# A change to a kernel

A Trainium2 kernel in Tile for eight cores. Each change is traced through the code before it is run; then its result is given, and at the end why.

## The inputs

From the reference program:

~~~python
D_MODEL = 1024
BATCH = 1
SEQ = 512
DEPTH = 1
CHUNK = 64
N_META = 16
HEAD_DIM = 64
N_Q_HEADS = 8
N_KV_HEADS = 2
Q_PER_KV = N_Q_HEADS // N_KV_HEADS
ATTN_WIDTH = N_Q_HEADS * HEAD_DIM
KV_WIDTH = N_KV_HEADS * HEAD_DIM
WINDOW = 128
WINDOW_CHUNKS = WINDOW // CHUNK
LRU_WIDTH = D_MODEL // 2
LRU_BLOCKS = 8
LRU_BLOCK = LRU_WIDTH // LRU_BLOCKS
CONV_WIDTH = 4
LRU_C = 8.0
MIX_WIDTH = ATTN_WIDTH + LRU_WIDTH
IN_WIDTH = ATTN_WIDTH + 2 * KV_WIDTH + 2 * LRU_WIDTH
D_FF = 2816
EPS = 1e-6
ATTN_SCALE = HEAD_DIM ** -0.5
NEG_INF = -1e30
kernel_name = "hymba_rglru_swa_sink_macaron"
_drawn_inputs = setup_float32
def setup_float32(seed: int = 0) -> dict:
    key = jax.random.key(0)
    ks = jax.random.split(key, 26)
    f32 = jnp.float32
    def nrm(k, shape, scale):
        return jax.random.normal(k, shape, f32) * scale
    def gain(k, shape):
        return 1.0 + 0.05 * jax.random.normal(k, shape, f32)
    a0 = jax.random.uniform(ks[14], (DEPTH, LRU_WIDTH), f32, minval=0.9, maxval=0.999)
    sig = a0 ** (1.0 / LRU_C)
    lru_lambda = jnp.log(sig) - jnp.log1p(-sig)
    return {
        "x": nrm(ks[0], (BATCH, SEQ, D_MODEL), 1.0),
        "meta_tokens": nrm(ks[1], (N_META, D_MODEL), 1.0),
        "ffn1_norm": gain(ks[2], (DEPTH, D_MODEL)),
        "ffn1_w_gate": nrm(ks[3], (DEPTH, D_MODEL, D_FF), D_MODEL ** -0.5),
        "ffn1_w_up": nrm(ks[4], (DEPTH, D_MODEL, D_FF), D_MODEL ** -0.5),
        "ffn1_w_down": nrm(ks[5], (DEPTH, D_FF, D_MODEL), D_FF ** -0.5),
        "mix_norm": gain(ks[6], (DEPTH, D_MODEL)),
        "w_in": nrm(ks[7], (DEPTH, D_MODEL, IN_WIDTH), D_MODEL ** -0.5),
        "attn_sinks": nrm(ks[8], (DEPTH, N_Q_HEADS), 1.0),
        "conv_w": nrm(ks[9], (DEPTH, CONV_WIDTH, LRU_WIDTH), CONV_WIDTH ** -0.5),
        "conv_b": nrm(ks[10], (DEPTH, LRU_WIDTH), 0.02),
        "lru_wa": nrm(ks[11], (DEPTH, LRU_BLOCKS, LRU_BLOCK, LRU_BLOCK), LRU_BLOCK ** -0.5),
        "lru_ba": nrm(ks[12], (DEPTH, LRU_BLOCKS, LRU_BLOCK), 0.02),
        "lru_wx": nrm(ks[13], (DEPTH, LRU_BLOCKS, LRU_BLOCK, LRU_BLOCK), LRU_BLOCK ** -0.5),
        "lru_bx": nrm(ks[15], (DEPTH, LRU_BLOCKS, LRU_BLOCK), 0.02),
        "lru_lambda": lru_lambda,
        "attn_out_norm": gain(ks[16], (DEPTH, ATTN_WIDTH)),
        "lru_out_norm": gain(ks[17], (DEPTH, LRU_WIDTH)),
        "w_out": nrm(ks[18], (DEPTH, MIX_WIDTH, D_MODEL), MIX_WIDTH ** -0.5),
        "ffn2_norm": gain(ks[19], (DEPTH, D_MODEL)),
        "ffn2_w_gate": nrm(ks[20], (DEPTH, D_MODEL, D_FF), D_MODEL ** -0.5),
        "ffn2_w_up": nrm(ks[21], (DEPTH, D_MODEL, D_FF), D_MODEL ** -0.5),
        "ffn2_w_down": nrm(ks[22], (DEPTH, D_FF, D_MODEL), D_FF ** -0.5),
        "final_norm": gain(ks[23], (D_MODEL,)),
    }
def setup_float32(seed=0):
    import zlib
    import numpy as np
    out = dict(_drawn_inputs(seed))
    spreads = {}
    factors = {'attn_sinks': 8.0, 'lru_ba': 8.0, 'lru_bx': 8.0, 'ffn2_norm': 3.917}
    for name, (base, spread) in spreads.items():
        noise = np.random.default_rng([zlib.crc32(name.encode()), seed]).standard_normal(out[name].shape)
        drawn = base * np.exp(spread * noise) if base else spread * noise
        out[name] = __import__('jax').numpy.asarray(drawn.astype(out[name].dtype))
    for name, factor in factors.items():
        out[name] = (out[name] * factor).astype(out[name].dtype)
    return out
def setup_inputs():
    return {k: jnp.asarray(v).astype(jnp.bfloat16) for k, v in setup_float32(0).items()}
~~~

## The kernel

This version passes the check below. Parts that the changes do not touch are left out, as marked.

~~~python
import math
from concourse import mybir
import concourse.bass as bass
from concourse.masks import make_identity
BF = mybir.dt.bfloat16
F = mybir.dt.float32
A = mybir.AluOpType
AF = mybir.ActivationFunctionType
AX = mybir.AxisListType
G8 = [list(range(8))]
EPS = 1e-6
FS = (128, 128, 96)
HW = (272, 256)
LN_EXP = "natural_log_exp_and_others"
def input_shard_spec():
    C = ("core_a", "core_b", "hbm")
    return {
        "ffn1_w_gate": (None, None, C),
        "ffn1_w_up": (None, None, C),
        "ffn1_w_down": (None, C, None),
        "ffn2_w_gate": (None, None, C),
        "ffn2_w_up": (None, None, C),
        "ffn2_w_down": (None, C, None),
    }
def kernel(tc, ins, outs):
    nc = tc.nc
    out = outs[0]
    V, S, P, T, Q = nc.vector, nc.scalar, nc.gpsimd, nc.tensor, nc.sync
    x, meta = ins["x"], ins["meta_tokens"]
    with tc.sbuf_pool(name="sb", bufs=1) as sb, \
# ... lines 31 to 33 left out
        with tc.manual_schedule():
            def bank(name, dt=F, n=512):
                return pp.tile([128, n], dt, name=name, tag="b")
            def dep(a, b, why="order"):
                tc.add_manual_dep(a.ins, b.ins.name, mybir.DependencyInfo(mybir.DependencyClass.Sync, mybir.DependencyReason.DATA), reason=why)
            bigs = []
            def big(out_, in_, after=None):
                i = Q.dma_start(out=out_, in_=in_)
                if len(bigs) >= 3:
                    dep(i, bigs[-3])
                if after is not None:
                    dep(i, after)
                bigs.append(i)
                return i
            S.preload_act_table_set(LN_EXP)
            zer = sb.tile([128, 180], BF, name="zer")
            V.memset(zer[:], 0.0)
            ones = sb.tile([128, 128], BF, name="ones")
            V.memset(ones[:], 1.0)
            hA_ = ph.tile([128, 512], F, name="hA", tag="hA")
            hB_ = ph.tile([128, 512], F, name="hB", tag="hB")
            hT = [t[:, 0:332].rearrange("p (c r) -> p c r", c=4) for t in (hA_, hB_)]
            def hcol(c):
                return hT[c // 4][:, c % 4, :]
            def warm2(n):
                t = bank("wm")
                for _ in range(n):
                    T.matmul(t[:, 0:180], ones[:], zer[:], start=True, stop=True)
            def warm(n, fresh=False, after=None):
                for k in range(n):
                    m = T.matmul(hA_[:, 332:512], ones[:], zer[:], start=fresh, stop=fresh, skip_group_check=True)
                    if after is not None and k == 0:
                        dep(m, after)
            xn = [sb.tile([128, 2, 1024], BF, name=f"xn{i}", tag=f"u{i}") for i in range(2)]
            xb = {3: xn[0][:, 0, :], 2: xn[0][:, 1, :], 1: xn[1][:, 0, :], 0: xn[1][:, 1, :]}
            xv = x[0, :, :].rearrange("(s b t) d -> b s t d", s=8, b=4)
            mn = sb.tile([16, 1024], BF, name="mn")
            par = sb.tile([52, 128], BF, name="par")
            wg1 = sb.tile([128, 8, 352], BF, name="wg1", tag="wg")
            wu1 = sb.tile([128, 8, 352], BF, name="wu1", tag="wu")
            wd1 = sb.tile([128, 3, 1024], BF, name="wd1", tag="wd1")
            Q.dma_start(out=xb[3], in_=xv[3])
            Q.dma_start(out=xb[2], in_=xv[2])
            S.dma_start(out=mn[:], in_=meta[:, :])
            S.dma_start(out=par[0:8, :], in_=ins["ffn1_norm"][0, :].rearrange("(r p) -> r p", p=128))
            for w_, nm_ in ((wg1, "ffn1_w_gate"), (wu1, "ffn1_w_up")):
                for i in range(2):
                    Q.dma_start(out=w_[:, 4 * i:4 * i + 4, :],
                                in_=ins[nm_][0, 512 * i:512 * i + 512, :].rearrange("(k p) f -> p k f", p=128))
            Q.dma_start(out=xb[1], in_=xv[1])
            Q.dma_start(out=xb[0], in_=xv[0])
            Q.dma_start(out=wd1[:, 0:2, :], in_=ins["ffn1_w_down"][0, 0:256, :].rearrange("(k p) f -> p k f", p=128))
            Q.dma_start(out=wd1[0:96, 2, :], in_=ins["ffn1_w_down"][0, 256:352, :])
            ident = sb.tile([128, 128], BF, name="ident")
            make_identity(nc, ident[:])
            epst = sb.tile([128, 1], F, name="epst")
            V.memset(epst[:], EPS)
            ssx = sb.tile([128, 5], F, name="ssx")
            V.memset(ssx[:], 0.0)
            tiny = sb.tile([128, 1], F, name="tiny")
            V.memset(tiny[:], -1.2e-7)
            den = sb.tile([128, 4], F, name="den")
            ssf = sb.tile([128, 2], F, name="ssf")
            sel16 = sb.tile([128, 16], BF, name="sel16")
            self_ = sb.tile([128, 16], F, name="self_")
            V.tensor_reduce(out=self_[:], in_=ident[:].rearrange("p (r m) -> p m r", r=8), axis=AX.X, op=A.add)
            V.tensor_scalar(out=sel16[:], in0=self_[:], scalar1=0.5, scalar2=None, op0=A.mult)
            selB = sb.tile([128, 2, 32], BF, name="selB")
            V.memset(selB[:], 0.0)
            for b in range(2):
                V.tensor_copy(out=selB[:, b, 16 * b:16 * b + 16], in_=sel16[:])
            gsel = sb.tile([128, 4, 32], F, name="gsel")
            gself = sb.tile([128, 32], F, name="gself")
            V.tensor_reduce(out=gself[:], in_=ident[:].rearrange("p (q m) -> p m q", q=4), axis=AX.X, op=A.add)
            V.tensor_copy(out=gsel[:], in_=gself[:].unsqueeze(1).to_broadcast([128, 4, 32]))
            id2 = sb.tile([128, 64], BF, name="id2")
            V.tensor_tensor(out=id2[:], in0=ident[:, 0:64], in1=ident[:, 64:128], op=A.add)
            sel3 = sb.tile([24, 3], BF, name="sel3")
            sel3f = sb.tile([24, 3], F, name="sel3f")
            V.tensor_reduce(out=sel3f[:], in_=ident[0:24, 0:24].rearrange("p (r m) -> p m r", r=8), axis=AX.X, op=A.add)
            V.tensor_scalar(out=sel3[:], in0=sel3f[:], scalar1=0.5, scalar2=None, op0=A.mult)
            ind = sb.tile([4, 332], BF, name="ind")
            V.tensor_copy(out=ind[:].rearrange("p (b r) -> p b r", b=4), in_=ident[0:4, 0:4].unsqueeze(2).to_broadcast([4, 4, 83]))
            V.memset(den[:], 0.0)
            V.memset(ssf[:], 0.0)
            xl = sb.tile([120, 1024], BF, name="xl")
            P.memset(xl[64:96, :], 0.0)
            qb = sb.tile([128, 4, 128], BF, name="qb")
            P.memset(qb[:], 0.0)
            xt = sb.tile([128, 4, 86], BF, name="xt")
            P.memset(xt[:, :, 0:3], 0.0)
            b0 = sb.tile([128, 4, 64], F, name="b0")
            P.memset(b0[:], 0.0)
            d0 = sb.tile([128, 4, 9], F, name="d0")
# ... lines 128 to 135 left out
            rx = sb.tile([128, 5], F, name="rx")
            xnT = sb.tile([128, 8, 528], BF, name="xnT")
            g1 = sb.tile([128, 8], F, name="g1")
            def sumsq(col, src, n, eng):
                junk = wk.tile([128, 1024], BF, name="junk", bufs=2)
                if eng is S:
                    S.activation(out=junk[0:n], in_=src, func=AF.Square, accum_out=ssx[0:n, col:col + 1])
                else:
                    V.scalar_tensor_tensor(out=junk[0:n], in0=src, scalar=1.0, in1=src, op0=A.mult, op1=A.mult,
                                           accum_out=ssx[0:n, col:col + 1])
            def rstd(c0, c1):
                S.activation(out=rx[:, c0:c1], in_=ssx[:, c0:c1], func=AF.Ln, bias=epst[:], scale=1.0 / 1024)
                S.activation(out=rx[:, c0:c1], in_=rx[:, c0:c1], func=AF.Exp, scale=-0.5)
            def diag(col, n):
                dg = wk.tile([128, 128], BF, name="dg", bufs=5)
                V.tensor_scalar(out=dg[0:n, 0:n], in0=ident[0:n, 0:n], scalar1=rx[0:n, col:col + 1], scalar2=None, op0=A.mult)
                return dg
            def xmm(b, dg):
                ts = []
                for h in range(2):
                    t = bank("xt")
                    for c in range(4):
                        T.matmul(t[:, 128 * c:128 * c + 128], xb[b][:, 512 * h + 128 * c:512 * h + 128 * c + 128], dg[:],
                                 start=(c == 0), stop=(c == 3))
                    ts.append(t)
                return ts
            def xev(b, ts, h):
                c0 = 16 + 128 * (3 - b)
                t = ts[h]
                if h == 0:
                    V.tensor_tensor(out=xnT[:, 0:4, c0:c0 + 128], in0=t[:].rearrange("p (c r) -> p c r", c=4),
                                    in1=g1[:, 0:4].unsqueeze(2).to_broadcast([128, 4, 128]), op=A.mult)
                else:
                    for c in range(4):
                        S.activation(out=xnT[:, 4 + c, c0:c0 + 128], in_=t[:, 128 * c:128 * c + 128], func=AF.Copy,
                                     scale=g1[:, 4 + c:5 + c])
            warm(28, True)
            pg = bank("pg", BF, 64)
            T.transpose(pg[:, 0:8], par[0:8, :], ident[0:8, 0:8])
            sumsq(0, xb[3], 128, S)
            rstd(0, 1)
            d3 = wk.tile([128, 128], BF, name="dg", bufs=5)
            S.activation(out=d3[:], in_=ident[:], func=AF.Copy, scale=rx[:, 0:1])
            sumsq(1, mn[:], 16, V)
            V.tensor_copy(out=g1[:], in_=pg[:, 0:8])
            sumsq(2, xb[2], 128, V)
            rstd(1, 3)
            t3 = xmm(3, d3)
            warm(12, True)
            xev(3, t3, 0)
            dm, d2 = diag(1, 16), diag(2, 128)
# ... lines 187 to 191 left out
            V.tensor_tensor(out=xnT[:, :, 0:16], in0=tm[:, 0:128].rearrange("p (c r) -> p c r", c=8),
                            in1=g1[:].unsqueeze(2).to_broadcast([128, 8, 16]), op=A.mult)
            xev(2, t2, 0)
            xev(2, t2, 1)
            sumsq(3, xb[1], 128, S)
            sumsq(4, xb[0], 128, V)
            rstd(3, 5)
            d1_, d0_ = diag(3, 128), diag(4, 128)
            pid = V.partition_id()
            mtab = sb.tile([128, 8], BF, name="mtab")
            V.memset(mtab[:], 0.0)
            V.memset(mtab[:, 0:1], -1e30 / 128)
            mrow = sb.tile([128, 128], BF, name="mrow")
            V.memset(mrow[:], 1.0)
            msel = sb.tile([128, 1], F, name="msel")
            V.tensor_copy(out=msel[:], in_=mtab[:, bass.ds(pid, 1)])
            V.tensor_scalar(out=mrow[:], in0=mrow[:], scalar1=msel[:], scalar2=None, op0=A.mult)
            rsel = sb.tile([120, 83], BF, name="rsel")
            V.memset(rsel[:], 0.0)
# ... lines 211 to 213 left out
            wqs = [sb.tile([128, 4, 512], BF, name=f"wqs{i}", tag=f"u{i}") for i in range(2)]
            wr = sb.tile([128, 8, 1280], BF, name="wr")
# ... lines 216 to 225 left out
            cb = sb.tile([4, 128], BF, name="cb")
            ba = sb.tile([4, 128], BF, name="ba")
            bx = sb.tile([4, 128], BF, name="bx")
# ... lines 229 to 231 left out
            wab = sb.tile([128, 4, 128], BF, name="wab")
            wxb = sb.tile([128, 4, 128], BF, name="wxb")
# ... lines 234 to 239 left out
            snk_b = sb.tile([128, 4], BF, name="snk_b")
            for h in range(2):
                P.dma_start(out=snk_b[64 * h:64 * h + 64, :], in_=ins["attn_sinks"][0, 4 * h:4 * h + 4].partition_broadcast(64))
            gfin = sb.tile([128, 256], BF, name="gfin")
            for q in range(4):
                P.dma_start(out=gfin[32 * q:32 * q + 32, :], in_=ins["final_norm"][256 * q:256 * q + 256].partition_broadcast(32))
            act1 = sb.tile([128, 3, 528], BF, name="act1")
            actm = sb.tile([128, 3, 40], BF, name="actm")
            pm = sb.tile([40, 1024], BF, name="pm")
            pb = [sb.tile([128, 1024], BF, name=f"pb{b}", tag=f"pb{b}") for b in range(4)]
            rm = sb.tile([128, 1024], BF, name="rm")
            rh = sb.tile([24, 1024], BF, name="rh")
            rb = [sb.tile([128, 1024], BF, name=f"rb{b}", tag=f"rb{b}") for b in range(4)]
            def mm_half(w_, ts, mv, width):
                for k in range(8):
                    for f in range(3):
                        n = FS[f]
                        T.matmul(ts[f][0:n, 0:width], w_[:, k, 128 * f:128 * f + n], mv(k), start=(k == 0), stop=(k == 7),
                                 skip_group_check=True)
            def glu(f, gs, us, dst, width):
                n = FS[f]
                sg = wk.tile([128, 272], F, name="sg")
                S.activation(out=sg[0:n, 0:width], in_=gs[f][0:n, 0:width], func=AF.Silu)
                V.tensor_tensor(out=dst, in0=us[f][0:n, 0:width], in1=sg[0:n, 0:width], op=A.mult)
            def down(act_ap, wd, m, dst, split=False):
                for c0, c1, e in ((0, 512, V), (512, 768, S), (768, 1024, V)) if split else ((0, 512, V), (512, 1024, S)):
                    t = bank("dn")
                    for f in range(3):
                        n = FS[f]
                        T.matmul(t[0:m, 0:c1 - c0], act_ap(f)[0:n], wd[0:n, f, c0:c1], start=(f == 0), stop=(f == 2))
                    if e is V:
                        ev = V.tensor_copy(out=dst[0:m, c0:c1], in_=t[0:m, 0:c1 - c0])
                    else:
                        S.copy(out=dst[0:m, c0:c1], in_=t[0:m, 0:c1 - c0])
                return ev
            def mmf(w_, t, f, mv, width):
                n = FS[f]
                for k in range(8):
                    T.matmul(t[0:n, 0:width], w_[:, k, 128 * f:128 * f + n], mv(k), start=(k == 0), stop=(k == 7))
# ... lines 279 to 282 left out
            dgc = sb.tile([128, 16, 128], BF, name="dgc")
            us = []
            def glu0(f):
                n = FS[f]
                glu(f, gs, us, act1[0:n, f, 0:272], 272)
                V.tensor_copy(out=actm[0:n, f, 0:16], in_=act1[0:n, f, 0:16])
                V.tensor_copy(out=actm[0:n, f, 16:40].rearrange("p (s j) -> p s j", s=8),
                              in_=act1[0:n, f, 0:128].rearrange("p (s t) -> p s t", s=8)[:, :, 13:16])
# ... lines 291 to 304 left out
            par_sb = sb.tile([128, 52], F, name="par_sb")
# ... lines 306 to 315 left out
            nsnk = sb.tile([128, 4], F, name="nsnk")
            V.tensor_scalar(out=nsnk[:], in0=snk_b[:], scalar1=-1.0, scalar2=None, op0=A.mult)
            wq = [sb.tile([128, 4, 512], BF, name=f"wq{i}", tag=f"w{i}") for i in range(2)]
            def fold_win(k):
                V.tensor_scalar(out=wr[:, k, :], in0=wr[:, k, :], scalar1=gmix[:, k:k + 1], scalar2=None, op0=A.mult)
            def fold_wq(k):
                V.tensor_scalar(out=wq[k // 4][:, k % 4, :].rearrange("p (j h d) -> p j h d", j=4, h=2),
                                in0=wqs[k // 4][:, k % 4, :].rearrange("p (h j d) -> p j h d", h=2, j=4),
                                scalar1=gmix[:, k:k + 1], scalar2=0.125, op0=A.mult, op1=A.mult)
            wo = sb.tile([128, 8, 1024], BF, name="wo")
            def fold_wo(k):
                g_ = ga[:, k:k + 1] if k < 4 else gl[:, k - 4:k - 3]
                V.tensor_scalar(out=wo[:, k, :], in0=wo[:, k, :], scalar1=g_, scalar2=None, op0=A.mult)
            for k in range(4):
                fold_win(k)
            with tc.collective(replica_groups=G8, shared_outs=[rm[:], rh[:]] + [r[:] for r in rb], sems=6) as cc:
                def send1(b):
                    i2 = cc.remote_dma_broadcast_einops(rb[b][:], pb[b][:], remote_sem=cc.sems[2 + b], rearrange="R (S p) f -> S (R p) f")
                    cc.wait_inc(cc.sems[2 + b], i2, acquire=[rb[b][:]])
                def blk(b):
                    return lambda f: act1[:, f, 16 + 128 * (3 - b):144 + 128 * (3 - b)]
                def hsum(b):
                    for c in range(8):
                        T.matmul(hcol(c)[:, 16 * b:16 * b + 16], rb[b][:, 128 * c:128 * c + 128], sel16[:],
                                 start=False, stop=(b == 0 and c % 4 == 3), skip_group_check=True)
# ... lines 341 to 366 left out
                wg2 = sb.tile([128, 8, 352], BF, name="wg2", tag="wg")
                wu2 = sb.tile([128, 8, 352], BF, name="wu2", tag="wu")
                wd2 = sb.tile([128, 3, 1024], BF, name="wd2", tag="wd2")
# ... lines 370 to 400 left out
                sp = sb.tile([128, 4], F, name="sp")
                spm = sb.tile([128, 4], F, name="spm")
# ... lines 403 to 408 left out
            hb = sb.tile([128, 8, 83], BF, name="hb")
            sq = sb.tile([128, 8, 83], BF, name="sq")
# ... lines 411 to 416 left out
            def xproj(b):
                for c in range(8):
                    T.matmul(xpv[:, b, :], wr[:, c, 256 + 128 * b:384 + 128 * b], hb[:, c, :],
                             start=(b == 0 and c == 0), stop=(b == 3 and c == 7), skip_group_check=True)
# ... lines 421 to 431 left out
            r1 = sb.tile([128, 83], F, name="r1")
            S.activation(out=r1[:], in_=ssb[:, 0:83], func=AF.Ln, bias=epst[:], scale=1.0 / 1024)
            S.activation(out=r1[:], in_=r1[:], func=AF.Exp, scale=-0.5)
            kt = sb.tile([128, 83], BF, name="kt")
            vt = sb.tile([83, 128], BF, name="vt")
            r1n = sb.tile([83, 1], F, name="r1n")
            r1q = sb.tile([128, 1], F, name="r1q")
            rj = sb.tile([128, 83], F, name="rj")
            kAll = sb.tile([128, 8, 64], BF, name="kAll")
            vAll = sb.tile([64, 8, 128], BF, name="vAll")
            cAll = sb.tile([128, 8, 8], F, name="cAll")
            cs_ = sb.tile([128, 8], F, name="cs_")
            with tc.collective(replica_groups=G8, shared_outs=[kAll[:], vAll[:], cAll[:]], sems=3) as cc:
# ... lines 445 to 455 left out
                kpr = sb.tile([128, 64], BF, name="kpr")
                vpr = sb.tile([80, 128], BF, name="vpr")
# ... lines 458 to 470 left out
                xc = sb.tile([128, 4, 83], BF, name="xc")
# ... lines 472 to 481 left out
                nm = sb.tile([128, 4], F, name="nm")
                pr = sb.tile([128, 4, 144], BF, name="pr")
                es = sb.tile([128, 4], F, name="es")
# ... lines 485 to 491 left out
                for i in range(2):
                    t = bank("sp")
                    tv = t[:, 0:288].rearrange("p (j r) -> p j r", j=2)
                    for jj in range(2):
                        j = 2 * i + jj
                        T.matmul(tv[:, jj, 64:144], qb[:, j, :], kt[:, 0:80], start=(jj == 0), stop=False, skip_group_check=True)
                    T.matmul(tv[:, :, 0:64], ones[:], mrow[:], start=False, stop=False, skip_group_check=True)
                    for jj in range(2):
                        j = 2 * i + jj
                        T.matmul(tv[:, jj, 0:64], qb[:, j, :], kpr[:], start=False, stop=(jj == 1), skip_group_check=True)
                    sps.append(tv)
                for c in range(8):
                    T.matmul(kv[0:83, 128:256], hb[:, c, :], wr[:, c, 128:256], start=False, stop=(c == 7), skip_group_check=True)
                vt_i = lambda: V.tensor_scalar(out=vt[:], in0=kv[0:83, 128:256], scalar1=r1n[:], scalar2=None, op0=A.mult)
                gp = bank("gp")
                gpv = gp[:, 0:256].rearrange("p (b r) -> p b r", b=4)
                for b in range(4):
                    for c in range(8):
                        T.matmul(gpv[:, b, :], wr[:, c, 768 + 128 * b:896 + 128 * b], hb[:, c, 0:64],
                                 start=(b == 0 and c == 0), stop=(b == 3 and c == 7), skip_group_check=True)
                for i in range(2):
                    V.tensor_reduce(out=nm[:, 2 * i:2 * i + 2], in_=sps[i], axis=AX.X, op=A.max, negate=True)
                tr = sb.tile([128, 4, 83], F, name="tr")
                ti = sb.tile([128, 4, 83], F, name="ti")
                la = sb.tile([128, 4, 83], F, name="la")
                aa = sb.tile([128, 4, 83], F, name="aa")
                e2 = sb.tile([128, 4, 83], F, name="e2")
                uu = sb.tile([128, 4, 83], F, name="uu")
                def pexp(j):
                    S.activation(out=pr[:, j, :], in_=sps[j // 2][:, j % 2, :], func=AF.Exp, bias=nm[:, j:j + 1], scale=r1q[:],
                                 accum_out=den[:, j:j + 1])
                S.activation(out=tr[:], in_=rps[0], func=AF.Exp, scale=-1.0)
                S.activation(out=tr[:], in_=tr[:], func=AF.Ln, bias=1.0)
                S.activation(out=ti[:], in_=rps[1], func=AF.Exp, scale=-1.0)
                S.activation(out=tr[:], in_=tr[:], func=AF.Exp, scale=-1.0)
                la_i = V.tensor_tensor(out=la[:], in0=tr[:], in1=sp[:].unsqueeze(2).to_broadcast([128, 4, 83]), op=A.mult)
                V.scalar_tensor_tensor(out=nm[:], in0=nm[:], scalar=r1q[:], in1=nsnk[:], op0=A.mult, op1=A.min)
                V.tensor_tensor(out=es[:], in0=nm[:], in1=nsnk[:], op=A.subtract)
                vt_i()
                i1 = cc.remote_dma_broadcast_einops(vAll[:], vt[0:64, :], remote_sem=cc.sems[1], repeat="R p f -> S p R f")
                cc.wait_inc(cc.sems[1], i1, acquire=[vAll[:]])
                warm(18, after=la_i)
                S.activation(out=ti[:], in_=ti[:], func=AF.Ln, bias=1.0)
                S.activation(out=aa[:], in_=la[:], func=AF.Exp)
                S.activation(out=e2[:], in_=la[:], func=AF.Exp, scale=2.0, bias=tiny[:])
                S.activation(out=ti[:], in_=ti[:], func=AF.Exp, scale=-1.0)
                S.activation(out=e2[:], in_=e2[:], func=AF.Ln, scale=-1.0, bias=1.0)
                su_i = S.activation(out=e2[:], in_=e2[:], func=AF.Exp, scale=0.5)
                gt = sb.tile([128, 4, 64], F, name="gt")
                gw = sb.tile([128, 4, 64], F, name="gw")
                V.tensor_tensor(out=gt[:], in0=gpv, in1=r1[:, 0:64].unsqueeze(1).to_broadcast([128, 4, 64]), op=A.mult)
                P.tensor_tensor(out=gw[:], in0=gt[:], in1=gt[:], op=A.mult)
                P.tensor_scalar(out=gw[:], in0=gw[:], scalar1=0.044715, scalar2=1.0, op0=A.mult, op1=A.add)
                P.tensor_tensor(out=gw[:], in0=gw[:], in1=gt[:], op=A.mult)
                ac = sb.tile([128, 4, 64], F, name="ac")
                ao = sb.tile([128, 4, 64], F, name="ao")
                V.tensor_copy(out=b0[:, :, 0:1], in_=aa[:, :, 19:20])
                V.memset(aa[:, :, 0:1], 0.0)
                V.memset(aa[:, :, 19:20], 0.0)
                V.tensor_copy(out=ao[:], in_=aa[:, :, 19:83])
                V.tensor_tensor(out=uu[:], in0=ti[:], in1=xc[:], op=A.mult)
                V.tensor_tensor_scan(out=ac[:].rearrange("p b t -> p (b t)"), data0=ao[:].rearrange("p b t -> p (b t)"),
                                     data1=b0[:].rearrange("p b t -> p (b t)"), initial=0.0, op0=A.mult, op1=A.add)
                V.tensor_tensor(out=uu[:], in0=uu[:], in1=e2[:], op=A.mult)
                d1 = sb.tile([128, 4, 9], F, name="d1")
                hh = sb.tile([128, 4, 83], F, name="hh")
                V.tensor_tensor_scan(out=hh[:].rearrange("p b t -> p (b t)"), data0=aa[:].rearrange("p b t -> p (b t)"),
                                     data1=uu[:].rearrange("p b t -> p (b t)"), initial=0.0, op0=A.mult, op1=A.add)
                V.tensor_copy(out=cs_[:, 0:4].unsqueeze(2), in_=ac[:, :, 63:64])
                cs_i = V.tensor_copy(out=cs_[:, 4:8].unsqueeze(2), in_=hh[:, :, 82:83])
                i0 = cc.remote_dma_broadcast_einops(cAll[:], cs_[:], remote_sem=cc.sems[2], repeat="R p f -> S p R f")
                cc.wait_inc(cc.sems[2], i0, acquire=[cAll[:]])
                big(w2[1][0][:, 4:8, :], w2[1][1][:, 4:8, :], after=cs_i)
                big(wd2[:, 0:2, :], ins["ffn2_w_down"][0, 0:256, :].rearrange("(k p) f -> p k f", p=128), after=cs_i)
                big(wd2[0:96, 2, :], ins["ffn2_w_down"][0, 256:352, :], after=cs_i)
                V.tensor_copy(out=d1[:, :, 0:1], in_=hh[:, :, 15:16])
                V.tensor_copy(out=vpr[0:64, :], in_=vAll[:, bass.ds(pidv, 1), :].rearrange("p o f -> p (o f)"))
                S.activation(out=es[:], in_=es[:], func=AF.Exp)
                warm(34, after=su_i)
                for j in range(4):
                    pexp(j)
                S.activation(out=gw[:], in_=gw[:], func=AF.Exp, scale=-2.0 * math.sqrt(2.0 / math.pi))
                S.activation(out=gw[:], in_=gw[:], func=AF.Ln, bias=1.0)
                S.activation(out=gw[:], in_=gw[:], func=AF.Exp, scale=-1.0)
            V.tensor_tensor(out=den[:], in0=den[:], in1=es[:], op=A.add)
            V.reciprocal(out=den[:], in_=den[:])
            for j in range(4):
                V.tensor_scalar(out=pr[:, j, :], in0=pr[:, j, :], scalar1=den[:, j:j + 1], scalar2=None, op0=A.mult)
            t1 = [bank("t1a", BF, 512), bank("t1b", BF, 512)]
            pt = [sb.tile([80, 512], BF, name=f"pt{a}") for a in range(2)]
            for k in range(8):
                P.tensor_scalar(out=wu2[:, k, :], in0=wu2[:, k, :], scalar1=g2[:, k:k + 1], scalar2=None, op0=A.mult)
            for j in range(4):
                for a in range(2):
                    T.transpose(t1[a][0:80, 128 * j:128 * j + 128], pr[:, j, 64 - 64 * a:144 - 64 * a], ident[:])
            S.copy(out=pt[0][:], in_=t1[0][0:80, :])
            V.tensor_copy(out=d0[:, :, 1:9], in_=cAll[:, :, 0:4].rearrange("p r b -> p b r"))
            V.tensor_copy(out=d1[:, :, 1:9], in_=cAll[:, :, 4:8].rearrange("p r b -> p b r"))
            cc_ = sb.tile([128, 4, 9], F, name="cc_")
            V.tensor_tensor_scan(out=cc_[:].rearrange("p b t -> p (b t)"), data0=d0[:].rearrange("p b t -> p (b t)"),
                                 data1=d1[:].rearrange("p b t -> p (b t)"), initial=0.0, op0=A.mult, op1=A.add)
            car = sb.tile([128, 4], F, name="car")
            V.tensor_copy(out=car[:].unsqueeze(2), in_=cc_[:, :, bass.ds(pid, 1)])
            V.tensor_copy(out=pt[1][:], in_=t1[1][0:80, :])
            yl = sb.tile([128, 4, 64], F, name="yl")
            V.tensor_tensor(out=yl[:], in0=ac[:], in1=car[:].unsqueeze(2).to_broadcast([128, 4, 64]), op=A.mult)
            V.tensor_tensor(out=gt[:], in0=gw[:], in1=gt[:], op=A.mult)
            V.tensor_tensor(out=yl[:], in0=yl[:], in1=hh[:, :, 19:83], op=A.add)
            V.tensor_tensor(out=yl[:], in0=yl[:], in1=gt[:], op=A.mult)
            warm2(6)
            yp = bank("yp")
            T.matmul(yp[:], vt[0:80, :], pt[0][:], start=True, stop=False)
            T.matmul(yp[:], vpr[:], pt[1][:], start=False, stop=True)
            ypv = yp[:].rearrange("p (j h q) -> p j h q", j=4, h=2)
            sqa = sb.tile([128, 4, 64], BF, name="sqa")
            for h in range(2):
                ps = slice(64 * h, 64 * h + 64)
                S.activation(out=sqa[ps], in_=ypv[ps, :, h, :], func=AF.Square)
            warm2(6)
            ssa = bank("ssa")
            for j in range(4):
                T.matmul(ssa[:, 0:64], ones[:], sqa[:, j, :], start=(j == 0), stop=(j == 3))
            sql = sb.tile([128, 4, 64], BF, name="sql")
            ra = sb.tile([128, 64], F, name="ra")
            S.activation(out=ra[:], in_=ssa[:, 0:64], func=AF.Ln, bias=epst[:], scale=1.0 / 512)
            S.activation(out=ra[:], in_=ra[:], func=AF.Exp, scale=-0.5)
            S.activation(out=sql[:], in_=yl[:], func=AF.Square)
            ya = sb.tile([128, 4, 64], BF, name="ya")
            for h in range(2):
                ps = slice(64 * h, 64 * h + 64)
                V.tensor_tensor(out=ya[ps], in0=ypv[ps, :, h, :], in1=ra[ps].unsqueeze(1).to_broadcast([64, 4, 64]), op=A.mult)
            def wout(k0, y, last):
                for c in range(8):
                    for k in range(4):
                        T.matmul(hcol(c)[:, 0:64], wo[:, k0 + k, 128 * c:128 * c + 128], y[:, k, :],
                                 start=False, stop=(last and k == 3 and c % 4 == 3), skip_group_check=True)
            for k in range(6, 8):
                fold_wo(k)
            for k in range(8):
                V.tensor_scalar(out=wg2[:, k, :], in0=wg2[:, k, :], scalar1=g2[:, k:k + 1], scalar2=None, op0=A.mult)
            ssl = bank("ssl")
            for j in range(4):
                T.matmul(ssl[:, 0:64], ones[:], sql[:, j, :], start=(j == 0), stop=(j == 3))
            warm2(4)
            wout(0, ya, False)
            rl = sb.tile([128, 64], F, name="rl")
            S.activation(out=rl[:], in_=ssl[:, 0:64], func=AF.Ln, bias=epst[:], scale=1.0 / 512)
            S.activation(out=rl[:], in_=rl[:], func=AF.Exp, scale=-0.5)
            yb = sb.tile([128, 4, 64], BF, name="yb")
            V.tensor_tensor(out=yb[:], in0=yl[:], in1=rl[:].unsqueeze(1).to_broadcast([128, 4, 64]), op=A.mult)
            warm2(4)
            wout(4, yb, True)
            T0 = (32, 0)
            h2a = [sb.tile([128, 8, 8, 32], BF, name=f"h2a{i}", tag=f"u{i}") for i in range(2)]
            oA = [sb.tile([128, 8, 256], BF, name=f"oA{i}", tag=f"w{i}") for i in range(2)]
            hi = [sb.tile([128, 8, 32], BF, name=f"hi{i}") for i in range(2)]
            lo = [sb.tile([128, 8, 32], BF, name=f"lo{i}") for i in range(2)]
            sq2 = sb.tile([128, 8, 64], BF, name="sq2")
            r2 = sb.tile([128, 64], F, name="r2")
            r2A = sb.tile([128, 8, 64], F, name="r2A")
            for i in range(2):
                cs = slice(4 * i, 4 * i + 4)
                S.copy(out=hi[0][:, cs, :], in_=hT[i][:, :, 32:64])
                V.tensor_copy(out=hi[1][:, cs, :], in_=hT[i][:, :, 0:32])
                S.activation(out=sq2[:, cs, :], in_=hT[i][:, :, 0:64], func=AF.Square)
            ss2 = bank("ss2")
            for c in range(8):
                T.matmul(ss2[:, 0:64], ones[:], sq2[:, c, :], start=(c == 0), stop=(c == 7))
            S.activation(out=r2[:], in_=ss2[:, 0:64], func=AF.Ln, bias=epst[:], scale=1.0 / 1024)
            S.activation(out=r2[:], in_=r2[:], func=AF.Exp, scale=-0.5)
            rc = [sb.tile([128, 1024], BF, name=f"rc{b}", tag=f"rb{b}") for b in range(4)]
            pc = [sb.tile([128, 1024], BF, name=f"pc{b}", tag=f"pb{b}") for b in range(4)]
            act2 = sb.tile([128, 3, 512], BF, name="act2")
            rf = sb.tile([128, 2], F, name="rf")
            ot = [sb.tile([128, 256], BF, name=f"ot{g}") for g in range(2)]
            S.preload_act_table(AF.Silu)
            with tc.collective(replica_groups=G8, shared_outs=[h[:] for h in h2a] + [r2A[:]] + [r[:] for r in rc] + [o[:] for o in oA], sems=9) as cc:
                def sendh(i):
                    i0 = cc.remote_dma_broadcast_einops(h2a[i][:], hi[i][:], remote_sem=cc.sems[i], repeat="R p c f -> S p R c f")
                    cc.wait_inc(cc.sems[i], i0, acquire=[h2a[i][:]])
                sendh(0)
# ... lines 673 to 675 left out
                for g in range(2):
                    for i in range(2):
                        cs = slice(4 * i, 4 * i + 4)
                        V.tensor_tensor(out=lo[g][:, cs, :], in0=hT[i][:, :, T0[g]:T0[g] + 32], in1=hi[g][:, cs, :], op=A.subtract)
                warm2(16)
                fp_ = ph.tile([128, 512], F, name="fp", tag="hA")
                fp = fp_[:].rearrange("p (g f) -> p g f", g=2)
                for g in range(2):
                    for c in range(8):
                        q = c // 2
                        t = fp[32 * q:32 * q + 32, g, 128 * (c % 2):128 * (c % 2) + 128]
                        T.matmul(t, hi[g][:, c, :], ident[:], start=(g == 0 and c % 2 == 0), stop=False, skip_group_check=True)
                        T.matmul(t, lo[g][:, c, :], ident[:], start=False, stop=False, skip_group_check=True)
                def mv2(i):
                    return lambda k: h2a[i][:, :, k, :].rearrange("p s (b t) -> p b s t", b=2)
                def send2(b):
                    i2 = cc.remote_dma_broadcast_einops(rc[b][:], pc[b][:], remote_sem=cc.sems[2 + b], rearrange="R (S p) f -> S (R p) f")
                    cc.wait_inc(cc.sems[2 + b], i2, acquire=[rc[b][:]])
                def blk2(b):
                    return lambda f: act2[:, f, 128 * ((b + 2) % 4):128 * ((b + 2) % 4) + 128]
                def fsum(b, g):
                    for q in range(4):
                        T.matmul(fp[32 * q:32 * q + 32, g, :], selB[:, b % 2, :], rc[b][:, 256 * q:256 * q + 256],
                                 start=False, stop=(g == 1 and b == 0), skip_group_check=True)
                def final(g):
                    junk = wk.tile([128, 256], BF, name="fjunk")
                    S.activation(out=junk[:], in_=fp[:, g, :], func=AF.Square, accum_out=ssf[:, g:g + 1])
                    t = bank("fs")
                    T.matmul(t[:, 0:1], gsel[:].rearrange("p a m -> p (a m)"), ssf[:, g:g + 1], start=True, stop=True)
                    S.activation(out=rf[:, g:g + 1], in_=t[:, 0:1], func=AF.Ln, bias=epst[:], scale=1.0 / 1024)
                    S.activation(out=rf[:, g:g + 1], in_=rf[:, g:g + 1], func=AF.Exp, scale=-0.5)
                    V.scalar_tensor_tensor(out=ot[g][:], in0=fp[:, g, :], scalar=rf[:, g:g + 1], in1=gfin[:], op0=A.mult, op1=A.mult)
                    i3 = cc.remote_dma_broadcast_einops(oA[g][:], ot[g][:], remote_sem=cc.sems[6 + g], repeat="R p f -> S p R f")
                    cc.wait_inc(cc.sems[6 + g], i3, acquire=[oA[g][:]])
                def gate2(f, i, gs):
                    n = FS[f]
                    rv = r2A[0:n, :, T0[i]:T0[i] + 32].rearrange("p s (b t) -> p b s t", b=2)
                    v4 = lambda t: t.rearrange("p (b s t) -> p b s t", b=2, s=8)
                    sg = wk.tile([128, 256], F, name="sg2", bufs=6)
                    V.tensor_tensor(out=v4(sg[0:n, :]), in0=v4(gs[f][0:n, 0:256]), in1=rv, op=A.mult)
                    S.activation(out=sg[0:n, :], in_=sg[0:n, :], func=AF.Silu)
                    P.tensor_tensor(out=v4(sg[0:n, :]), in0=v4(sg[0:n, :]), in1=rv, op=A.mult)
                    return sg
                def up2(f, i, us, sg):
                    n = FS[f]
                    V.tensor_tensor(out=act2[0:n, f, 256 * i:256 * i + 256], in0=us[f][0:n, 0:256], in1=sg[0:n, :], op=A.mult)
                gs, us, sgs = [], [], []
                for f in range(3):
                    gs.append(bank("g2p"))
                    mmf(wg2, gs[f], f, mv2(0), 256)
                    sgs.append(gate2(f, 0, gs))
                for f in range(3):
# ... lines 728 to 758 left out
~~~

## The check

Each version is built for the chip and then run in the instruction-level simulator with its race detector on. The run must end, and the outputs must be finite and agree with the reference within bounds. A version can fail by a data race, a semaphore race, a deadlock, NaN or inf, wrong values, a read of memory that it has not written, or a refusal by the build. The simulator fills memory that was never written with NaN and refuses most reads of bytes that still belong to an earlier tile. Tile gives a tile its slot at its first write; tiles of one tag take their slots in the order in which the code first writes them, while other ready work may be reordered; a deadlock over slots is found when the kernel is built.

## Change 1, to the kernel above

~~~diff
--- before.py
+++ after.py
@@ -91,7 +91,7 @@
             ssx = sb.tile([128, 5], F, name="ssx")
             V.memset(ssx[:], 0.0)
             tiny = sb.tile([128, 1], F, name="tiny")
-            V.memset(tiny[:], -1.2e-7)
+            V.memset(tiny[:], 1.0 + 1.2e-7)
             den = sb.tile([128, 4], F, name="den")
             ssf = sb.tile([128, 2], F, name="ssf")
             sel16 = sb.tile([128, 16], BF, name="sel16")
@@ -169,16 +169,17 @@
                     for c in range(4):
                         S.activation(out=xnT[:, 4 + c, c0:c0 + 128], in_=t[:, 128 * c:128 * c + 128], func=AF.Copy,
                                      scale=g1[:, 4 + c:5 + c])
-            warm(28, True)
+            warm(20, True)
             pg = bank("pg", BF, 64)
             T.transpose(pg[:, 0:8], par[0:8, :], ident[0:8, 0:8])
+            warm(8, True)
             sumsq(0, xb[3], 128, S)
             rstd(0, 1)
             d3 = wk.tile([128, 128], BF, name="dg", bufs=5)
             S.activation(out=d3[:], in_=ident[:], func=AF.Copy, scale=rx[:, 0:1])
             sumsq(1, mn[:], 16, V)
+            sumsq(2, xb[2], 128, V)
             V.tensor_copy(out=g1[:], in_=pg[:, 0:8])
-            sumsq(2, xb[2], 128, V)
             rstd(1, 3)
             t3 = xmm(3, d3)
             warm(12, True)
@@ -262,7 +263,7 @@
                 S.activation(out=sg[0:n, 0:width], in_=gs[f][0:n, 0:width], func=AF.Silu)
                 V.tensor_tensor(out=dst, in0=us[f][0:n, 0:width], in1=sg[0:n, 0:width], op=A.mult)
             def down(act_ap, wd, m, dst, split=False):
-                for c0, c1, e in ((0, 512, V), (512, 768, S), (768, 1024, V)) if split else ((0, 512, V), (512, 1024, S)):
+                for c0, c1, e in ((0, 512, V), (512, 768, S), (768, 1024, S)) if split else ((0, 512, V), (512, 1024, S)):
                     t = bank("dn")
                     for f in range(3):
                         n = FS[f]
@@ -533,9 +534,10 @@
                 warm(18, after=la_i)
                 S.activation(out=ti[:], in_=ti[:], func=AF.Ln, bias=1.0)
                 S.activation(out=aa[:], in_=la[:], func=AF.Exp)
-                S.activation(out=e2[:], in_=la[:], func=AF.Exp, scale=2.0, bias=tiny[:])
+                V.tensor_tensor(out=e2[:], in0=aa[:], in1=aa[:], op=A.mult)
                 S.activation(out=ti[:], in_=ti[:], func=AF.Exp, scale=-1.0)
-                S.activation(out=e2[:], in_=e2[:], func=AF.Ln, scale=-1.0, bias=1.0)
+                pexp(0)
+                S.activation(out=e2[:], in_=e2[:], func=AF.Ln, scale=-1.0, bias=tiny[:])
                 su_i = S.activation(out=e2[:], in_=e2[:], func=AF.Exp, scale=0.5)
                 gt = sb.tile([128, 4, 64], F, name="gt")
                 gw = sb.tile([128, 4, 64], F, name="gw")
@@ -567,8 +569,8 @@
                 V.tensor_copy(out=d1[:, :, 0:1], in_=hh[:, :, 15:16])
                 V.tensor_copy(out=vpr[0:64, :], in_=vAll[:, bass.ds(pidv, 1), :].rearrange("p o f -> p (o f)"))
                 S.activation(out=es[:], in_=es[:], func=AF.Exp)
-                warm(34, after=su_i)
-                for j in range(4):
+                warm(22, after=su_i)
+                for j in range(1, 4):
                     pexp(j)
                 S.activation(out=gw[:], in_=gw[:], func=AF.Exp, scale=-2.0 * math.sqrt(2.0 / math.pi))
                 S.activation(out=gw[:], in_=gw[:], func=AF.Ln, bias=1.0)
@@ -579,7 +581,7 @@
                 V.tensor_scalar(out=pr[:, j, :], in0=pr[:, j, :], scalar1=den[:, j:j + 1], scalar2=None, op0=A.mult)
             t1 = [bank("t1a", BF, 512), bank("t1b", BF, 512)]
             pt = [sb.tile([80, 512], BF, name=f"pt{a}") for a in range(2)]
-            for k in range(8):
+            for k in range(6):
                 P.tensor_scalar(out=wu2[:, k, :], in0=wu2[:, k, :], scalar1=g2[:, k:k + 1], scalar2=None, op0=A.mult)
             for j in range(4):
                 for a in range(2):
@@ -598,15 +600,18 @@
             V.tensor_tensor(out=gt[:], in0=gw[:], in1=gt[:], op=A.mult)
             V.tensor_tensor(out=yl[:], in0=yl[:], in1=hh[:, :, 19:83], op=A.add)
             V.tensor_tensor(out=yl[:], in0=yl[:], in1=gt[:], op=A.mult)
+            for k in range(6, 8):
+                fold_wo(k)
             warm2(6)
             yp = bank("yp")
-            T.matmul(yp[:], vt[0:80, :], pt[0][:], start=True, stop=False)
-            T.matmul(yp[:], vpr[:], pt[1][:], start=False, stop=True)
-            ypv = yp[:].rearrange("p (j h q) -> p j h q", j=4, h=2)
+            for a, v_ in ((0, vt), (1, vpr)):
+                for h in range(2):
+                    T.matmul(yp[64 * h:64 * h + 64, 0:256], v_[0:80, 64 * h:64 * h + 64],
+                             pt[a][:].rearrange("p (j h q) -> p j h q", j=4, h=2)[:, :, h, :],
+                             start=(a == 0), stop=(a == 1), skip_group_check=True)
+            ypv = yp[:, 0:256].rearrange("p (j q) -> p j q", j=4)
             sqa = sb.tile([128, 4, 64], BF, name="sqa")
-            for h in range(2):
-                ps = slice(64 * h, 64 * h + 64)
-                S.activation(out=sqa[ps], in_=ypv[ps, :, h, :], func=AF.Square)
+            S.activation(out=sqa[:], in_=ypv, func=AF.Square)
             warm2(6)
             ssa = bank("ssa")
             for j in range(4):
@@ -617,18 +622,12 @@
             S.activation(out=ra[:], in_=ra[:], func=AF.Exp, scale=-0.5)
             S.activation(out=sql[:], in_=yl[:], func=AF.Square)
             ya = sb.tile([128, 4, 64], BF, name="ya")
-            for h in range(2):
-                ps = slice(64 * h, 64 * h + 64)
-                V.tensor_tensor(out=ya[ps], in0=ypv[ps, :, h, :], in1=ra[ps].unsqueeze(1).to_broadcast([64, 4, 64]), op=A.mult)
+            V.tensor_tensor(out=ya[:], in0=ypv, in1=ra[:].unsqueeze(1).to_broadcast([128, 4, 64]), op=A.mult)
             def wout(k0, y, last):
                 for c in range(8):
                     for k in range(4):
                         T.matmul(hcol(c)[:, 0:64], wo[:, k0 + k, 128 * c:128 * c + 128], y[:, k, :],
                                  start=False, stop=(last and k == 3 and c % 4 == 3), skip_group_check=True)
-            for k in range(6, 8):
-                fold_wo(k)
-            for k in range(8):
-                V.tensor_scalar(out=wg2[:, k, :], in0=wg2[:, k, :], scalar1=g2[:, k:k + 1], scalar2=None, op0=A.mult)
             ssl = bank("ssl")
             for j in range(4):
                 T.matmul(ssl[:, 0:64], ones[:], sql[:, j, :], start=(j == 0), stop=(j == 3))
@@ -639,6 +638,10 @@
             S.activation(out=rl[:], in_=rl[:], func=AF.Exp, scale=-0.5)
             yb = sb.tile([128, 4, 64], BF, name="yb")
             V.tensor_tensor(out=yb[:], in0=yl[:], in1=rl[:].unsqueeze(1).to_broadcast([128, 4, 64]), op=A.mult)
+            for k in range(8):
+                V.tensor_scalar(out=wg2[:, k, :], in0=wg2[:, k, :], scalar1=g2[:, k:k + 1], scalar2=None, op0=A.mult)
+            for k in range(6, 8):
+                V.tensor_scalar(out=wu2[:, k, :], in0=wu2[:, k, :], scalar1=g2[:, k:k + 1], scalar2=None, op0=A.mult)
             warm2(4)
             wout(4, yb, True)
             T0 = (32, 0)
@@ -651,9 +654,14 @@
             r2A = sb.tile([128, 8, 64], F, name="r2A")
             for i in range(2):
                 cs = slice(4 * i, 4 * i + 4)
-                S.copy(out=hi[0][:, cs, :], in_=hT[i][:, :, 32:64])
-                V.tensor_copy(out=hi[1][:, cs, :], in_=hT[i][:, :, 0:32])
-                S.activation(out=sq2[:, cs, :], in_=hT[i][:, :, 0:64], func=AF.Square)
+                if i == 0:
+                    S.copy(out=hi[0][:, cs, :], in_=hT[i][:, :, 32:64])
+                    S.copy(out=hi[1][:, cs, :], in_=hT[i][:, :, 0:32])
+                else:
+                    V.tensor_copy(out=hi[0][:, cs, :], in_=hT[i][:, :, 32:64])
+                    V.tensor_copy(out=hi[1][:, cs, :], in_=hT[i][:, :, 0:32])
+                for g in range(2):
+                    S.activation(out=sq2[:, cs, T0[g]:T0[g] + 32], in_=hi[g][:, cs, :], func=AF.Square)
             ss2 = bank("ss2")
             for c in range(8):
                 T.matmul(ss2[:, 0:64], ones[:], sq2[:, c, :], start=(c == 0), stop=(c == 7))
@@ -677,7 +685,6 @@
                     for i in range(2):
                         cs = slice(4 * i, 4 * i + 4)
                         V.tensor_tensor(out=lo[g][:, cs, :], in0=hT[i][:, :, T0[g]:T0[g] + 32], in1=hi[g][:, cs, :], op=A.subtract)
-                warm2(16)
                 fp_ = ph.tile([128, 512], F, name="fp", tag="hA")
                 fp = fp_[:].rearrange("p (g f) -> p g f", g=2)
                 for g in range(2):
@@ -686,6 +693,7 @@
                         t = fp[32 * q:32 * q + 32, g, 128 * (c % 2):128 * (c % 2) + 128]
                         T.matmul(t, hi[g][:, c, :], ident[:], start=(g == 0 and c % 2 == 0), stop=False, skip_group_check=True)
                         T.matmul(t, lo[g][:, c, :], ident[:], start=False, stop=False, skip_group_check=True)
+                warm2(8)
                 def mv2(i):
                     return lambda k: h2a[i][:, :, k, :].rearrange("p s (b t) -> p b s t", b=2)
                 def send2(b):
~~~

### Trace

1. Hunks in order.
 a. `tiny` memset goes from -1.2e-7 to 1.0 + 1.2e-7 (SBUF [128,1] fp32).
 b. `warm(28, True)` becomes 20, the `pg` transpose, then 8; `sumsq(2, ...)` moves before the `g1` copy (`ssx` col 2, tag `junk`, bank `pg`).
 c. `down(split=True)`: columns 768:1024 are evacuated by S instead of V.
 d. `e2` is made by V as `aa*aa`; its Ln takes `bias=tiny`; `pexp(0)` moves earlier (`pr[:,0]`, `den[:,0:1]`).
 e. `warm(34)` becomes 22 and the loop runs `range(1, 4)`.
 f. P folds `wu2` k 0..5; V folds k 6, 7 later. `fold_wo(6..7)` moves earlier, the `wg2` folds later.
 g. `yp` is made by four M=64 matmuls into columns 0:256; `sqa` and `ya` become single instructions.
 h. `hi` copies are redistributed over S and V; `sq2` is squared from `hi`.
 i. `warm2(16)` before `fp_` becomes `warm2(8)` after it.

2. Hunk b. `warm(…, True)` writes `hA_[:, 332:512]` with start and stop both set; the transpose writes the separate bank `pg`. Could the later start destroy partial sums in hA? No printed accumulation into hA precedes it, and the following `warm(12, True)` clears the same bank again. The `junk` order is still sumsq 0, 1, 2. `rstd(1, 3)` reads ssx columns 1 and 2 after both writers. `g1` is written before `xev(3, t3, 0)`. Could the `pg` bank be held in a cycle? The `g1` copy waits on the transpose and on V's earlier squares, whose inputs are DMA loads; none needs a later PSUM bank. Closed.

3. Hunk c. For the split, the three pieces are 0:512 on V, 512:768 on S and 768:1024 on S. Each is its own bank tile `dn` with the same extents, so dst coverage is whole. `ev` is now the 0:512 copy, where before it was the 768:1024 copy. Is it always bound? The first piece is always V, so yes. The non-split form already returned that piece. What the caller does with `ev` is in omitted lines; data dependences of dst are tracked by tile accesses, so the printed code shows only a changed ordering hint.

4. Hunk d, values. Before: e2 = exp(2·la − 1.2e-7), then Ln(1 − e2). Now: e2 = aa², then Ln(1.00000012 − e2). Can the Ln argument reach zero? The fp32 spacing above 1 is 1.19e-7, so the constant stores as 1 + 1.19e-7. With la ≤ 0, aa is at most 1 and aa² at most 1, leaving 1.19e-7, which is positive. With aa = 0 the argument is just above 1. At a0 = 0.999 the log is about −0.001·r; with r = 0.1, 1 − a² is about 2e-4, against a rounding error near 1e-7: about 0.05%, harmless. The Trainium skill (ScalarE activation LUTs) gives Exp a measured error of up to 165 ULP, so a value above 1 for tiny |la| is a precision concern; the old form had only the same size of margin.

5. Hunk d, order. V's `V.tensor_tensor(out=e2[:], in0=aa[:], in1=aa[:])` waits on S's `aa`; S's Ln waits on V's `e2`. Could this be a cycle? S's order is ti Ln, aa Exp, ti Exp, pexp(0), e2 Ln. `aa` needs `la`, which V issues earlier. V then runs nm, es, vt, e2, none of which awaits the later S Ln. Acyclic. Does the later `V.memset(aa[:, :, 0:1], 0.0)` spoil the square? It is written after the square, so the access history orders the write behind that read. Both inputs are fp32 SBUF in the same quadrant, so the operand is legal. `e2` is first written here in full, [128,4,83], before the Ln.

6. pexp(0) reads `sps[0][:, 0, :]`, `nm[:, 0:1]` and `r1q`. Is `nm` final by then? `V.scalar_tensor_tensor(out=nm[:], ...)` is written earlier and is the last writer of nm; `r1q` is already read there. sps[0] closes with `stop=(jj == 1)` before that. `den` was zeroed at the top; only column 0 is written here, and columns 1..3 by the loop. All four are done before `den + es`. The sps[0] bank is still last read by pexp(1). Dropping to 22 warms only shortens filler into hA columns 332:512. Closed.

7. Hunk f. P covers k = 0..5, V covers 6 and 7: eight slices, each scaled once. `fold_wo(6)` and `(7)` read `gl[:, 2:3]` and `gl[:, 3:4]`, and still precede `wout(4, yb, True)`, the reader of k 4..7. wg2 and wu2 folds precede the `mmf` calls. Could V stall for ever on a weight load? The printed loads into w2 and wd2 wait on `cs_i`, which V issues before any of these folds. Closed.

8. Hunk g, shapes. lhsT is `v_[0:80, 64h:64h+64]`: K = 80, M = 64. rhs is pt's 512 columns as j4 h2 q64, with h picked: [80,4,64], step 128 elements for j. Output is 64 partitions × 256 columns, 1 KiB of a bank. Old useful values were rows 64h.. with columns (j, h, q); now they sit at (j, q) in the same rows, matching `ypv` "p (j q)". An unequal rank of rhs and output is not new semantics: element counts agree, 256 each. Output start partitions are 0 and 64, legal column-tile positions; operands start at partition 0. vt has 83 rows and vpr has 80, so 0:80 is inside both, and the old code read the same rows.

9. Written bits. Order: (a0,h0) start, (a0,h1) start, (a1,h0) add, (a1,h1) add. Does the second start erase the first half? The Trainium skill (PSUM) states that the zero region is the bank × the 32-partition quadrants written, and that groups in different quadrants of one bank are independent. h0 writes quadrants 0-1 and h1 quadrants 2-3, so the (a1,h0) bits survive and it adds. All four use one row tile, so the row-tile collision does not arise. Columns 256:512 are never read, since both consumers use `ypv`.

10. `sqa` on S reads all 128 partitions of `ypv` after the stops; `ya` on V waits on `ra`, which descends from sqa through ssa. S and V therefore do not read the bank together. ra broadcasts [128,64] to [128,4,64], matching. Closed.

11. Hunk h. For i = 0, S writes hi[0] and hi[1] for c 0..3; for i = 1, V writes c 4..7. All 16 slices are filled before `sendh(0)`. `sq2[:, cs, T0[g]:T0[g]+32]`: g = 0 takes hi[0], which is rows 32:64, into 32:64; g = 1 into 0:32. All 64 columns are written. Squaring bf16 values gives relative errors near 2^-8 per term at most, averaged over 1024 terms: negligible. S awaits V only for i = 1, and V's copies need only hT[1]. Closed.

12. Hunk i. `fp_` takes tag hA; its first matmul waits for the hT[0] readers, the `hi` copies and the `lo` subtractions, all written before. The `wm` bank stays between `ss2` and the first `g2p` bank in printed code, so the b-tag order is unchanged; fp_ is in a different tag. Lines 673 to 675 are left out, but they precede both positions.

13. Ranking: no fault on any printed line. The riskiest access is the split `yp` accumulation with two starts in one bank; the quadrant-wise zero region closes it, and `fsum` rests on the same property across the four quadrants of fp. The residual risk is an unseen use of `ev` or `tiny`. The forecast is a pass.

Verdict before the run: it passes the check (chance of passing: 88 in 100).

### Result

The version passed the check.

## Why change 1 passed

A near version read memory that it had not written, or went out of bounds:

~~~text
concourse.bass_interp.WorkerFailure: Worker process crashed during simulation: 1 (exit code 1), 2 (exit code 1), 3 (exit code 1), 4 (exit code 1), 5 (exit code 1), 6 (exit code 1), 7 (exit code 1), 8 (exit code 1)
Worker 1 raised RuntimeError: Attempt to read data for sbuf tensor e2_943 (id: 114) accessed memory that's uninitialized
(The other workers' errors are in this exception's `raised`, and on stderr.)
~~~

From that version to this one:

~~~diff
--- before.py
+++ after.py
@@ -535,4 +535,5 @@
                 S.activation(out=ti[:], in_=ti[:], func=AF.Ln, bias=1.0)
                 S.activation(out=aa[:], in_=la[:], func=AF.Exp)
+                V.tensor_tensor(out=e2[:], in0=aa[:], in1=aa[:], op=A.mult)
                 S.activation(out=ti[:], in_=ti[:], func=AF.Exp, scale=-1.0)
                 pexp(0)
@@ -541,5 +542,4 @@
                 gt = sb.tile([128, 4, 64], F, name="gt")
                 gw = sb.tile([128, 4, 64], F, name="gw")
-                V.tensor_tensor(out=e2[:], in0=aa[:], in1=aa[:], op=A.mult)
                 V.tensor_tensor(out=gt[:], in0=gpv, in1=r1[:, 0:64].unsqueeze(1).to_broadcast([128, 4, 64]), op=A.mult)
                 P.tensor_tensor(out=gw[:], in0=gt[:], in1=gt[:], op=A.mult)
~~~

The version holds because `e2` now gets its first bytes from `V.tensor_tensor(out=e2[:], in0=aa[:], in1=aa[:], op=A.mult)`, written between the Exp that makes `aa` and `S.activation(out=e2[:], in_=e2[:], func=AF.Ln, scale=-1.0, bias=tiny[:])`. The change removed `S.activation(out=e2[:], in_=la[:], func=AF.Exp, scale=2.0, bias=tiny[:])`, which had filled `e2` on S in the base kernel.

The square moves that first write to another engine. Tile derives the S-after-V wait from the written order, so the square must be written before the Ln. There it covers all of [128, 4, 83], and V reaches it without needing the Ln.

In the near version the same square stood after `gw = sb.tile(...)`, below both the Ln and the Exp with `scale=0.5`. The Ln then had no earlier writer to wait for, and the simulator reported `sbuf tensor e2_943` as "uninitialized". The message does not name the instruction; the reader is likely that Ln, the first read of `e2`.

The deciding rule comes from the written order in the code and from the check's rule on unwritten memory, which the message reports. The near version on a chip: not run.

The trace in hindsight. The forecast was right. Step 5 decided it: "`e2` is first written here in full, [128,4,83], before the Ln", with an acyclic V and S order. That is exactly the point the near version breaks. Step 13 called the split `yp` the riskiest access; the near run points at `e2` instead, and step 5 had already closed that one. Recomputed: the margin of 1.19e-7, the 0.05% estimate, 256 columns as 1 KiB and the 16 `hi` slices. One bound is too small: step 11 allows errors near 2^-8 per term at most, but rounding a value to bf16 can already cost 2^-8 and squaring doubles that to about 2^-7. Averaged over 1024 terms this leaves the step's conclusion standing. The pass settles the doubts over `ev` and the `yp` starts in the simulator only. Steps 3 and 12 touched left-out lines, and step 6 took `r1q` as written there.

To carry over. When a change replaces the instruction that first fills a tile, especially by one on another engine, check that the new writer is written above every reader, an in-place activation included. Tile orders a read only after writes that precede it in the code.
